# A change to a kernel

A Trainium2 kernel in raw Bass. Each change is traced through the code before it is run; then its result is given, and at the end why.

## The inputs

From the reference program:

~~~python
D_MODEL = 1024
BATCH = 1
SEQ = 256
DEPTH = 2
N_MIXERS = 4
RMS_EPS = 1e-6
D_FF = ((8 * D_MODEL // 3 + 255) // 256) * 256
DA_HEAD_DIM = 64
DA_HEADS = D_MODEL // (2 * DA_HEAD_DIM)
DA_QBLOCK = 128
RT_HEADS = 4
RT_KEY_DIM = D_MODEL // RT_HEADS
RT_VAL_DIM = 2 * RT_KEY_DIM
RT_CHUNK = 128
SG_WIDTH = 3 * D_MODEL
SG_GROUPS = 8
SG_CHUNK = 128
LRU_WIDTH = ((4 * D_MODEL // 3 + 255) // 256) * 256
LRU_BLOCK = 128
LRU_BLOCKS = LRU_WIDTH // LRU_BLOCK
CONV_WIDTH = 4
RG_C = 8.0
DEPTH_2 = 1
CHUNK = 64
N_PAST_CHUNKS = 8
BAND = (N_PAST_CHUNKS + 1) * CHUNK
ATT_HEADS = 8
ATT_HEAD_DIM = 64
ATT_WIDTH = ATT_HEADS * ATT_HEAD_DIM
MAX_REL = 256
N_REL = 2 * MAX_REL + 1
DN_HEADS = 4
DN_HEAD_DIM = 128
DN_WIDTH = DN_HEADS * DN_HEAD_DIM
CONV_K = 4
D_FF_2 = 4 * D_MODEL
EPS = 1e-6
SPLITS = [ATT_WIDTH, 2 * ATT_WIDTH, 3 * ATT_WIDTH,
          3 * ATT_WIDTH + 3 * DN_WIDTH,
          3 * ATT_WIDTH + 4 * DN_WIDTH,
          3 * ATT_WIDTH + 4 * DN_WIDTH + DN_HEADS]
def setup_inputs(seed=0):
    out = dict(first_inputs(seed))
    for name, value in second_inputs(seed + 1).items():
        if name != "x":
            out[name + "_2"] = value
    return out
def setup_inputs(seed=0):
    import zlib
    import numpy as np
    out = dict(_drawn_inputs(seed))
    spreads = {}
    factors = {'ffn1_norm': 2.981,
     'ffn2_norm': 4.856,
     'da_q_gain': 2.907,
     'da_k_gain': 2.851,
     'da_subln': 3.195,
     'rt_subln': 32.218,
     'att_q_gain_2': 3.797,
     'att_k_gain_2': 3.771,
     'att_out_gain_2': 21.867,
     'dn_out_gain_2': 32.512,
     'rel_bias_2': 7.787,
     'dn_a_log_2': 5.125,
     'ffn_norm_gain_2': 8.0}
    for name, (base, spread) in spreads.items():
        noise = np.random.default_rng([zlib.crc32(name.encode()), seed]).standard_normal(out[name].shape)
        drawn = base * np.exp(spread * noise) if base else spread * noise
        out[name] = __import__('jax').numpy.asarray(drawn.astype(out[name].dtype))
    for name, factor in factors.items():
        out[name] = (out[name] * factor).astype(out[name].dtype)
    return out
~~~

## The kernel

This version passes the check below. Parts that the changes do not touch are left out, as marked.

~~~python
from contextlib import ExitStack
import numpy as np
import concourse.bass as bass
from concourse import mybir
ALU = mybir.AluOpType
ACT = mybir.ActivationFunctionType
AX_X = mybir.AxisListType.X
F32 = mybir.dt.float32
F32R = mybir.dt.float32r
P = 128
T = 256
D = 1024
KD = D // P
EPS = 1e-6
RING = 3
BLOCK = 2048
FF = 2816
FFC = FF // 256
DA_H, DA_DH = 8, 64
LAM_INIT = 0.8 - 0.6 * float(np.exp(-0.3 * 0))
RT_H, RT_DK, RT_DV = 4, 256, 512
AT_H, AT_DH, N_REL, MAX_REL = 8, 64, 513, 256
CHUNK = 64
DN_H, DN_D, CONV_K = 4, 128, 4
# ... lines 25 to 28 left out
C_IDENT = 0
# ... lines 30 to 35 left out
def constants():
# ... lines 37 to 45 left out
    for n in range(LEVELS):
        half = 1 << n
# ... lines 48 to 60 left out
def first_then_second_block(nc, A, out):
    ctx = ExitStack()
    with ctx:
        def sb(name, shape, dt=F32):
            return ctx.enter_context(nc.sbuf_tensor(name, shape, dt))
        def sem(name):
            return ctx.enter_context(nc.semaphore(name))
        raw = sb("raw", [P, RING, BLOCK])
        w_hi = sb("w_hi", [P, RING, BLOCK], F32R)
        w_lo = sb("w_lo", [P, RING, BLOCK], F32R)
        x = sb("x", [P, 2, D])
# ... lines 72 to 78 stand in the diff
        hid = sb("hid", [P, 2, 512])
        square = hid[:, :, :].rearrange("p t n -> p (t n)")
        hT_hi = sb("hT_hi", [P, 4, T], F32R)
        hT_lo = sb("hT_lo", [P, 4, T], F32R)
        ident_r = hT_lo[:, 0, 0:P]
        diag_bias = hT_hi[:, :, :].rearrange("p a (b n) -> p (a b) n", b=2)
        table = sb("table", [P, C_END])
        room = sb("room", [P, 2 * 6144])
        rstd_row = room[:, 2 * 6144 - T:2 * 6144]
# ... lines 88 to 93 stand in the diff
        out_scale = sb("out_scale", [P, 2])
        neghalf = sb("neghalf", [P, 64])
        da_gain = sb("da_gain", [P, 2])
        lam_exp = sb("lam_exp", [P, 4])
# ... lines 98 to 113 left out
        da_proj, at = carve(0, 2, 3072)
        prob, at = carve(at, 2, 2, 384)
        prob1, at = carve(at, 384)
        mixed, at = carve(at, 2, 384)
        mixT, at = carve(at, 384)
        head_out, at = carve(at, 2, P)
        da_lam, at = carve(at, 4, DA_DH)
        lam_prod, at = carve(at, 2, DA_DH)
        subln, at = carve(at, P)
        rt_q, at = carve(0, 2, D)
        rt_k, at = carve(at, 2, D)
        rt_v, at = carve(at, 2, RT_H * RT_DV)
        rt_g, at = carve(at, 2, RT_H * RT_DV)
# ... lines 127 to 136 left out
        mx_dn, at = carve(0, 3, 2, 512)
        mx_gate, at = carve(at, 2, 512)
        mx_att, at = carve(at, 3, 2, 512)
        free = at
        conv_in, at = carve(at, 12, CONV_K - 1 + T)
        conv_v, at = carve(at, 4, T)
# ... lines 143 to 151 left out
        def flat(ap):
            return ap.rearrange("p a b -> p (a b)")
# ... lines 154 to 158 left out
        dn_XT = by_pair(flat(conv_v)[:, 0:512])
        dn_LT = by_pair(xg[:, 0, 0:512])
        dn_exprow = by_pair(xg[:, 1, :])
        dn_Y = by_pair(flat(dn_khT)[:, 0:512])
        dn_val = by_pair(room[:, free:free + 1024])
        dn_kcT = [by_pair(room[:, free + 2048 + c * 512:free + 2560 + c * 512]) for c in range(2)]
        dn_state, dn_vnew = [xg[:, 0, 0:512], flat(kT[:, 4:6, :])], xg[:, 0, 512:1024]
        dn_y = room[:, 0:1024].rearrange("p (t n) -> p t n", t=2)
        sq8 = by_pair(square)
# ... lines 168 to 176 stand in the diff
        att_gain = sb("att_gain", [P, 2])
        tail_w = sb("tail_w", [P, KD, 8])
        tail_hi = sb("tail_hi", [P, KD, 8], F32R)
# ... lines 180 to 189 left out
        bank = [ctx.enter_context(nc.psum_tensor(f"bank{i}", [P, 512], F32)) for i in range(8)]
        ident = table[:, C_IDENT:C_IDENT + P]
        raw_full = [sem(f"raw_full{s}") for s in range(RING)]
        hi_ready = sem("hi_ready")
# ... lines 194 to 208 stand in the diff
        ss_ready = sem("ss_ready")
        rstd_ready = sem("rstd_ready")
        pool_chain = sem("pool_chain")
# ... lines 212 to 228 left out
        qk_sumsq = sem("qk_sumsq")
# ... lines 230 to 336 left out
        first = {}
        total = 0
        PHASES = [("ffn0", FFN_BLOCKS), ("da_in", 12), ("da_out", 4), ("ffn1", FFN_BLOCKS),
                  ("ffn2", FFN_BLOCKS), ("rt_in", 24), ("rt_out", 8), ("ffn3", FFN_BLOCKS),
                  ("mix_in", 14), ("mix_out", 4), ("ff2", 4 * FF2C)]
        for name, blocks in PHASES:
            first[name] = total
# ... lines 344 to 359 stand in the diff
                    if a not in ("da_in", "rt_in", "mix_in")]
        level = [table[:, C_LEVEL + n * CHUNK:C_LEVEL + n * CHUNK + CHUNK].unsqueeze(1).to_broadcast([P, 8, CHUNK])
                 for n in range(LEVELS)]
# ... lines 363 to 374 left out
        def _(sp):
            def claim(n, turns):
                sp.wait_ge(lo_ready, n + 1 + RING * turns)
            def load_in_pair(n, w, j, c, turns=0):
                claim(n, turns)
                rows = w.rearrange("(j k p) n -> j p k n", k=4, p=P)[j]
                dst = raw[:, n % RING, :].rearrange("p (k h n) -> p k h n", k=4, h=2)
                for h in range(2):
                    sp.dma_start(dst[:, :, h, :], rows[:, :, bass.ds(c * 256 + h * FF, 256)])\
                        .then_inc(raw_full[n % RING], 16)
            def load_in(n, w, j, col, turns=0):
                claim(n, turns)
                rows = w.rearrange("(j k p) n -> j p k n", k=4, p=P)[j]
                dst = raw[:, n % RING, :].rearrange("p (k n) -> p k n", k=4)
                for h in range(2):
                    sp.dma_start(dst[:, 2 * h:2 * h + 2, :], rows[:, 2 * h:2 * h + 2, bass.ds(col, 512)])\
                        .then_inc(raw_full[n % RING], 16)
            def load_out(n, w, r, turns=0):
                claim(n, turns)
# ... lines 394 to 404 stand in the diff
                ks = slice(2 * kh, 2 * kh + 2)
                for h in range(2):
                    sp.dma_start(dst[:, ks, h, :], rows[:, ks, h * FF:h * FF + 256])\
                        .then_inc(raw_full[0] if kh else raw_half, 16)
            def ffn(f, n0, first_loaded=False):
# ... lines 410 to 412 left out
                with sp.Fori(0, FFC - 1) as i:
# ... lines 414 to 426 left out
            def ff2(n0):
# ... lines 428 to 441 left out
            def load_da():
                for s, name in enumerate(("da_q_gain", "da_k_gain")):
                    for m in range(2):
                        sp.dma_start(da_gain[m * DA_DH:(m + 1) * DA_DH, s:s + 1],
                                      A[name].rearrange("a d -> d a")).then_inc(da_small, 16)
                sp.dma_start(da_lam[:, :, :], A["da_lambda"][0].partition_broadcast(P)).then_inc(da_small, 16)
                sp.dma_start(subln[:, :], A["da_subln"][0].partition_broadcast(P)).then_inc(da_small, 16)
                sp.dma_start(bias[:, :, :].rearrange("p h n -> p (h n)"), A["c_alibi"]).then_inc(bias_full, 16)
            def load_mix():
                w = A["w_in_2"][0].rearrange("(k p) n -> p k n", p=P)
                sp.dma_start(tail_w[:, :, :], w[:, :, 3584:3592]).then_inc(mx_small, 16)
                for dst, src in ((a_log, A["dn_a_log_2"][0]), (dt_bias, A["dn_dt_bias_2"][0])):
                    sp.dma_start(dst[:, :], src.partition_broadcast(P)).then_inc(mx_small, 16)
                for s, name in enumerate(("att_q_gain_2", "att_k_gain_2")):
                    for m in range(2):
                        sp.dma_start(att_gain[m * AT_DH:(m + 1) * AT_DH, s:s + 1],
                                      A[name].rearrange("a d -> d a")).then_inc(mx_small, 16)
            for q in range(4):
                t, cols = q % 2, slice(q // 2 * 512, q // 2 * 512 + 512)
                sp.dma_start(piece(x, q), A["x"][0, t * P:t * P + P, cols]).then_inc(x_full[q], 16)
                if q == 1:
# ... lines 463 to 485 stand in the diff
            ff2(first["ff2"])
            sp.wait_ge(x_stored, 64)
        @block.scalar
        def _(act):
            def split(n, turns=0):
                act.wait_ge(raw_full[n % RING], 32 * (n // RING + 1) + 32 * turns)
                used(act, n - RING, turns)
                act.activation(w_hi[:, n % RING, :], raw[:, n % RING, :], ACT.Copy).then_inc(hi_ready, 1)
            def norm(g, n=None):
                def squares(t):
                    if g:
                        act.wait_ge(resid_done, 4 * (g - 1) + t + 3)
                    if 2 * g + t:
# ... lines 499 to 537 stand in the diff
                act.activation(dst, bank[at + b][:, T:2 * T], ACT.Copy).then_inc(cross_ready, 1)
            def ffn(f, n0):
                cb = FFC * f
                def silu(c, i=0, at=4):
                    for b in range(4):
# ... lines 543 to 550 left out
                        else:
                            dst = (relu, relu, hid)[b][:, 0, b % 2 * T:b % 2 * T + T]
                            cross_terms(b, at, 3 * (cb + c) + b + 1 + 3 * i, dst)
                def turn(c, i=0, at=0):
                    act.wait_ge(hid_ready, 2 * (cb + c + 1) + 2 * i)
                    if at == 0:
                        used(act, n0 + 1, i)
                    act.activation(flat(hT_hi[:, at:at + 2, :]), hid[:, 0, :], ACT.Copy).then_inc(ht_hi_ready, 1)
                def row():
                    act.wait_ge(row_psum, f + 1)
                    act.activation(rstd_row, bank[4][:, 0:T], ACT.Copy).then_inc(row_ready, 1)
# ... lines 562 to 580 left out
            def ff2(n0):
                def take(c, n_j1, i=0, turns=0, at=4):
                    for b in range(4):
                        dst = relu[:, b // 2, b % 2 * T:b % 2 * T + T]
# ... lines 585 to 591 left out
                def turn(c, n, b, i=0, turns=0):
                    act.wait_ge(hid_ready, 88 + 4 * c + 2 * b + 2 + 4 * i)
                    used(act, n + b, turns)
                    act.activation(flat(hT_hi[:, 2 * b:2 * b + 2, :]), relu[:, b, :], ACT.Copy).then_inc(ht_hi_ready, 1)
# ... lines 596 to 622 left out
            def da():
# ... lines 624 to 632 left out
                def turned_q(c):
                    act.wait_ge(qk_turned, 2 * c + 1)
                    act.activation(qT[:, 2 * c:2 * c + 2, :].rearrange("p h n -> p (h n)"), bank[(6, 0, 0, 2)[c]][:, :], ACT.Copy,
                                   scale=da_gain[:, 0:1]).then_inc(qT_ready, 1)
                def exponentials(i, m):
# ... lines 638 to 640 left out
                    for b in range(2):
                        cols = slice(0, P) if b == 0 else slice(P, 384)
                        act.activation(prob[:, i % 2, m, cols], bank[6 + m][:, cols], ACT.Exp,
                                       bias=neg_max[:, i % 2, 2 * m + b:2 * m + b + 1],
                                       accum_out=p_sum[:, i % 2, 2 * m + b:2 * m + b + 1])\
# ... lines 646 to 651 left out
                def out_squares(h):
                    act.wait_ge(o_psum, h + 1)
                    for t in range(2):
# ... lines 655 to 658 left out
                        act.activation(square[:, 0:P], bank[5][:, t * P:t * P + P], ACT.Square,
                                       accum_out=head_ss[:, t:t + 1]).then_inc(o_sumsq, 1)
# ... lines 661 to 717 left out
            def rt():
                n0, n1 = first["rt_in"], first["rt_out"]
                def turned_y(h):
                    dst, _, at = rt_yT[h]
                    for t in range(2):
                        act.wait_ge(yT_psum, 2 * h + t + 1)
                        act.activation(dst[:, at:at + 4, t * P:t * P + P], by_four(bank[(6 if h else 0) + t][:, :]),
                                       ACT.Copy).then_inc(yT_hi, 1)
# ... lines 726 to 732 stand in the diff
                    if m:
                        split(n0 + 2 * m + 2)
                    if m in (6, 7):
                        for c in range(2 * (m - 6), 2 * (m - 6) + 2):
                            act.wait_ge(qk_turned, 8 + 2 * c + 1)
                            act.activation(qT[:, 2 * c:2 * c + 2, :].rearrange("p h n -> p (h n)"), bank[6][:, :],
                                           ACT.Copy).then_inc(qT_ready, 1)
# ... lines 740 to 743 left out
                    if m >= 8:
                        h = m - 8
                        act.wait_ge(o_psum, 8 + h + 1)
                        for t in range(2):
# ... lines 748 to 750 left out
                            act.activation(square[:, t * 512:t * 512 + 512], bank[4 + t][:, :], ACT.Square,
                                           accum_out=head_ss[:, t:t + 1]).then_inc(o_sumsq, 1)
# ... lines 753 to 758 left out
            def mix():
# ... lines 760 to 772 left out
                def silu(s):
                    act.wait_ge(mx_conv, 12 * s + 12)
                    act.activation(flat(conv_out[s]), flat(conv_out[s]), ACT.Silu).then_inc(mx_silu, 1)
# ... lines 776 to 780 left out
                def squares(s):
                    if s:
                        act.wait_ge(mx_dnss, 1)
                    act.wait_ge(mx_tok, 2 * s + 2)
                    act.activation(flat(sq8), flat(dn_tok[s]), ACT.Square).then_inc(mx_dnsq, 1)
                def probabilities(i):
# ... lines 787 to 789 left out
                    for b in range(2):
                        cols = slice(0, P) if b == 0 else slice(P, 384)
# ... lines 792 to 794 left out
                def turned_probabilities(h):
# ... lines 796 to 798 left out
                    act.activation(probT, bank[2][:, 0:384], ACT.Copy).then_inc(mx_PT, 1)
                def turned_output(p, b):
                    for t in range(2):
                        act.wait_ge(yT_psum, 8 + 2 * p + t + 1)
                        act.activation(xT_hi[:, 4 * p:4 * p + 4, t * P:t * P + P], by_four(bank[b + t][:, :]), ACT.Copy)\
                            .then_inc(yT_hi, 1)
                act.wait_ge(rt_decayed, 2 * RT_H)
# ... lines 806 to 812 stand in the diff
                act.dma_start(dn_gain, A["dn_out_gain_2"][0].partition_broadcast(P)).then_inc(mx_small, 16)
                act.dma_start(out_gain, A["att_out_gain_2"][0].partition_broadcast(P)).then_inc(mx_small, 16)
                dst = [mx_dn[:, m, :, :] for m in range(3)] + [mx_att[:, m, :, :] for m in range(3)] + [mx_gate]
                def read(m):
                    read_chunk(n0, 18, m, dst[m], ACT.Silu if m == 6 else ACT.Copy, mx_pair[m])
                for m in range(3):
# ... lines 819 to 821 left out
                    if m == 0:
                        act.wait_ge(mx_small, MX_SMALL)
                        act.activation(tail_hi[:, :, :], tail_w[:, :, :], ACT.Copy).then_inc(mx_tail_hi, 1)
                    read(m)
                act.wait_ge(mx_tail, 1)
                act.activation(tail_row, bank[6][0:8, 0:T], ACT.Copy).then_inc(mx_tail_sb, 1)
# ... lines 828 to 833 left out
                act.activation(conv_w[:, :], bank[7][:, 0:48], ACT.Copy).then_inc(mx_convw, 1)
                act.wait_ge(mx_convw, 1)
                act.wait_ge(mx_abs, 1)
                act.activation(ez, uu, ACT.Exp, scale=-1.0).then_inc(mx_exp, 1)
# ... lines 838 to 886 left out
                for n in range(1, LEVELS):
                    act.wait_ge(mx_Y, n)
                    act.activation(flat(dn_Y), bank[4][:, :], ACT.Copy).then_inc(mx_Ysb, 1)
# ... lines 890 to 895 left out
                for b in (1, 0):
                    if b == 0:
                        act.wait_ge(mx_vnew, 1)
                    act.activation(flat(quarter(dn_val, b)), bank[4 + b][:, :], ACT.Copy).then_inc(mx_valsb, 1)
# ... lines 900 to 908 left out
                act.activation(square[:, 0:512], bank[4][:, :], ACT.Square).then_inc(mx_osq, 1)
                turned_output(0, 0)
                act.wait_ge(mx_O, 4)
                act.activation(square[:, 512:1024], bank[5][:, :], ACT.Square).then_inc(mx_osq, 1)
                turned_output(1, 6)
                split(n1 + 3)
# ... lines 915 to 938 stand in the diff
                act.dma_start(out[0].rearrange("(t p) d -> p t d", p=P)[:, q % 2, q // 2 * 512:q // 2 * 512 + 512],
                              piece(x, q)).then_inc(x_stored, 16)
        @block.gpsimd
        def _(pool):
# ... lines 943 to 947 left out
            def norm(g):
                pool.wait_ge(ss_ready, 2 * (g + 1))
                link(pool.tensor_scalar(meansq[:, :], sumsq[:, :], 1.0 / D, EPS, ALU.mult, ALU.add))
                pool.tensor_tensor(rstd[:, :], meansq[:, :], neghalf[:, 0:2], ALU.pow).then_inc(rstd_ready, 1)
                if g in (0, 2, 3, 5):
                    pool.wait_ge(rstd_ready, g + 1)
                    pool.tensor_scalar(out_scale[:, :], rstd[:, :], 0.5, None, ALU.mult).then_inc(scale_ready, 1)
                elif g == 7:
                    pool.wait_ge(rstd_ready, g + 1)
                    pool.tensor_tensor(out_scale[:, :], rstd[:, :], rstd[:, :], ALU.mult).then_inc(scale_ready, 1)
            def split(n):
                pool.wait_ge(lo_ready, RING + n)
                pool.wait_ge(hi_ready, n + 1)
                pool.tensor_tensor(w_lo[:, n % RING, :], raw[:, n % RING, :], w_hi[:, n % RING, :].bitcast(F32),
                                   ALU.subtract).then_inc(lo_ready, 1)
# ... lines 963 to 1081 left out
        def _(dve):
# ... lines 1083 to 1091 left out
            def split(n, turns=0):
                dve.wait_ge(hi_ready, n + 1 + RING * turns)
                dve.tensor_tensor(w_lo[:, n % RING, :], raw[:, n % RING, :], w_hi[:, n % RING, :].bitcast(F32),
                                  ALU.subtract).then_inc(lo_ready, 1)
            def ff2(n0):
                def square_relu(c, i=0, at=4):
                    done = 4 * (44 + c) + 4 * i
# ... lines 1099 to 1104 left out
                def turn(c, b, i=0):
                    dve.wait_ge(ht_hi_ready, 44 + 2 * c + b + 1 + 2 * i)
                    dve.tensor_tensor(flat(hT_lo[:, 2 * b:2 * b + 2, :]), relu[:, b, :],
                                      flat(hT_hi[:, 2 * b:2 * b + 2, :]).bitcast(F32), ALU.subtract)\
                        .then_inc(ht_lo_ready, 1)
# ... lines 1110 to 1124 left out
                for b in range(2):
                    turn(FF2C - 1, b)
            def residual(phase, q, scale):
                if q < 3:
                    dve.wait_ge(acc_done, 3 * phase + q + 1)
                else:
                    used(dve, last_out[phase])
                if scale is None and q == 0:
                    dve.wait_ge(scale_ready, SCALES[phase])
                factor = out_scale[:, q % 2:q % 2 + 1] if scale is None else scale
                dve.scalar_tensor_tensor(piece(x, q), bank[q][:, :], factor, piece(x, q), ALU.mult, ALU.add)\
# ... lines 1136 to 1192 stand in the diff
            def ffn(f, n0):
                cb = FFC * f
                def hidden(c, i=0, at=4):
                    done = 4 * (cb + c) + 4 * i
                    cols = [slice(0, T), slice(T, 2 * T)]
                    for b in range(2):
                        whole(relu[:, 1, cols[b]], at, b, relu[:, 0, cols[b]], done + b + 1)
                    if at == 0:
                        dve.wait_ge(row_ready, f + 1)
                    dve.wait_ge(in_taken, done + 2)
# ... lines 1203 to 1205 left out
                    for b in range(2):
# ... lines 1207 to 1209 left out
                        dve.wait_ge(in_taken, done + b + 3)
                        dve.tensor_tensor(hid[:, 0, cols[b]], hid[:, 1, cols[b]], relu[:, 0, cols[b]], ALU.mult)\
                            .then_inc(hid_ready, 1)
                def turn(c, i=0, at=0):
                    dve.wait_ge(ht_hi_ready, cb + c + 1 + i)
                    dve.tensor_tensor(flat(hT_lo[:, at:at + 2, :]), hid[:, 0, :],
                                      flat(hT_hi[:, at:at + 2, :]).bitcast(F32), ALU.subtract).then_inc(ht_lo_ready, 1)
# ... lines 1217 to 1232 left out
            def da():
# ... lines 1234 to 1252 left out
                def mix_maps(h):
# ... lines 1254 to 1258 left out
                    for b in range(2):
                        cols = slice(0, P) if b == 0 else slice(P, 384)
# ... lines 1261 to 1264 left out
                    for b in range(2):
                        cols = slice(0, P) if b == 0 else slice(P, 384)
# ... lines 1267 to 1384 left out
            def mix():
# ... lines 1386 to 1605 left out
                for t in range(2):
                    dve.tensor_tensor(by_four(dn_y[:, t, :]), by_four(bank[4 + t][:, :]), wide(dn_rstd[:, 0, 4 * t:4 * t + 4]),
# ... lines 1608 to 1611 left out
                split(n1 + 3)
                split(n1 + 4)
            dve.sem_inc(lo_ready, RING)
# ... lines 1615 to 1629 stand in the diff
        @block.tensor
        def _(pe):
            def split_product(dst, lT_hi, lT_lo, r_hi, r_lo, start, stop):
                pe.matmul(dst, lT_hi, r_hi, start=start, stop=False)
                pe.matmul(dst, lT_hi, r_lo, start=False, stop=False)
# ... lines 1635 to 1656 stand in the diff
                        mm.then_inc(done, 1)
                mm.then_inc(wt_used, 1)
            def out_block(n, lhs, k0, start, stop, turns=0, norm=None, accs=range(4)):
                wait_block(n, turns)
                hi = w_hi[:, n % RING, :].rearrange("p (k n) -> p k n", k=2)
                lo = w_lo[:, n % RING, :].rearrange("p (k n) -> p k n", k=2)
                for q in accs:
                    if q == 3 and norm is not None:
                        turn(norm, 0)
                    tok = slice(q % 2 * P, q % 2 * P + P)
                    cols = slice(q // 2 * 512, q // 2 * 512 + 512)
                    for k in range(2):
                        mm = split_product(bank[q][:, :], lhs[0][:, k0 + k, tok], lhs[1][:, k0 + k, tok],
                                           hi[:, k, cols], lo[:, k, cols], start and k == 0, stop and k == 1)
                    if stop and q < 3:
                        mm.then_inc(acc_done, 1)
                    elif q == 3:
                        mm.then_inc(wt_used, 1)
# ... lines 1675 to 1712 stand in the diff
                    if j == 1 and b < 3:
                        mm.then_inc(in_done, 1)
                    if row is not None and b == 1:
                        pe.wait_ge(rstd_ready, norm + 1)
                        for t in range(2):
                            tr = pe.matmul(bank[4][:, t * P:t * P + P], rstd[:, t:t + 1].to_broadcast([P, P]), ident,
                                           start=t == 0, stop=t == 1)
                        tr.then_inc(row_psum, 1)
# ... lines 1721 to 1728 stand in the diff
                        pe.wait_ge(lo_half, 1)
                    for b in range(4):
                        cols = slice(b * P, b * P + P)
                        for k in (2 * kh, 2 * kh + 1):
                            pe.matmul(bank[b][:, :], hi[:, k, cols], flat(xT[:, k, :, :]), start=k == 0, stop=False)
                            mm = pe.matmul(bank[b][:, T:2 * T], lo[:, k, cols], xT_hi[:, k, :], start=False, stop=False)
# ... lines 1735 to 1755 left out
            def ff2(n0):
# ... lines 1757 to 1787 left out
            def da():
                n0 = first["da_in"]
                both = ident_r.unsqueeze(1).to_broadcast([P, 2, P])
                def out_part(h, q):
# ... lines 1792 to 1798 left out
                    cols = slice(h % 2 * D + q // 2 * 512, h % 2 * D + q // 2 * 512 + 512)
                    tok = slice(q % 2 * P, q % 2 * P + P)
# ... lines 1801 to 1806 left out
                def half_block(u, t):
# ... lines 1808 to 1815 left out
                    hi, lo = by_four(w_hi[:, n % RING, :]), by_four(w_lo[:, n % RING, :])
                    tok = slice(t * P, t * P + P)
# ... lines 1818 to 1989 left out
            def mix():
# ... lines 1991 to 2150 left out
                for s in range(2):
                    pe.wait_ge(mx_dnn, s + 1)
                    for t in range(2):
                        for h in range(4):
                            tr = pe.transpose(bank[4 + s * 2 + t][:, h * P:h * P + P], dn_tok[s][:, 4 * t + h, :], ident)
# ... lines 2156 to 2161 left out
                for b, rhs in ((4, dn_khT), (7, dn_qhT)):
                    for u in range(8):
                        for r in halves:
                            tok = slice(u // 4 * P + r.start, u // 4 * P + r.stop)
# ... lines 2166 to 2221 left out
                out_block(n1 + 1, (xT_hi, xT_lo), 2, False, False, accs=(1, 2, 3))
                pe.wait_ge(yT_lo, 8 + 4)
                out_block(n1 + 2, (xT_hi, xT_lo), 4, False, False)
                out_block(n1 + 3, (xT_hi, xT_lo), 6, False, True, norm=7)
            pe.sem_inc(wt_used, RING)
            def keep_busy(count):
                for _ in range(count):
                    pe.matmul(bank[0][0:64, 0:64], neghalf[:, :], neghalf[:, :], start=True, stop=True)
# ... lines 2230 to 2239 stand in the diff
            ffn(2, first["ffn2"])
            rt()
            ffn(3, first["ffn3"])
            mix()
            ff2(first["ff2"])
USED = ["x", "ffn1_norm", "ffn1_w_in", "ffn1_w_out", "mix_norm", "ffn2_norm", "ffn2_w_in", "ffn2_w_out",
        "da_w_in", "da_q_gain", "da_k_gain", "da_lambda", "da_subln", "da_w_out", "rt_w_in", "rt_subln",
        "rt_w_out", "mix_norm_gain_2", "w_in_2", "att_q_gain_2", "att_k_gain_2", "rel_bias_2",
        "att_out_gain_2", "dn_conv_w_2", "dn_a_log_2", "dn_dt_bias_2", "dn_out_gain_2", "w_out_2",
        "ffn_norm_gain_2", "w_ff1_2", "w_ff2_2"]
def program(nc, shapes):
    A = {}
    for name, (shape, dtype) in shapes.items():
        A[name] = nc.dram_tensor(f"in_{name}", shape, dtype, kind="ExternalInput").ap()
# ... lines 2254 to 2263 left out
~~~

## The check

Each version is built for the chip and then run in the instruction-level simulator with its race detector on. The run must end, and the outputs must be finite and agree with the reference within bounds. A version can fail by a data race, a semaphore race, a deadlock, NaN or inf, wrong values, a read of memory that it has not written, or a refusal by the build. The simulator fills memory that was never written with NaN and refuses most reads of bytes that still belong to an earlier tile. The race detector takes semaphore waits and drains, with what follows from them, as order. Queue order serves between TensorE's matmuls and transposes, except in the row-tile case below; on another engine it does not order a compute instruction's write after an earlier compute instruction's read, whatever the distance. It also counts as data races, when nothing orders them, two engines on one PSUM bank and 32-partition quadrant, reads included; two matmuls from different row tiles of one tiling mode into one bank and quadrant; and two Pool instructions in which different Q7 cores both read or both write the same 16 partitions, the cores being counted from each operand's start partition. A wait on an engine's compute instruction covers its earlier compute instructions. Most reads of SBUF or PSUM bytes last written under another tensor's name are refused, padding included.

## Change 1, to the kernel above

~~~diff
--- before.py
+++ after.py
@@ -72,7 +72,7 @@
         xg = sb("xg", [P, 2, D])
         xT = sb("xT", [P, KD, 2, T], F32R)
         xT_hi, xT_lo = xT[:, :, 0, :], xT[:, :, 1, :]
-        gains = sb("gains", [P, 2, D])
+        late = sb("late", [P, 768])
         with nc.sbuf_tensor("relu", [P, 2, 512], F32) as relu:
             pass
         off_bias = sb("off_bias", [P, 8, P], F32R)
@@ -88,6 +88,7 @@
         qT = sb("qT", [P, 8, T])
         kT = sb("kT", [P, 8, T])
         bias = sb("bias", [P, 8, T])
+        gain_cols = sb("gain_cols", [P, 64])
         sumsq = sb("sumsq", [P, 2])
         meansq = sb("meansq", [P, 2])
         rstd = sb("rstd", [P, 2])
@@ -168,9 +169,10 @@
         dn_MT = [by_pair(square[:, 0:512]), by_pair(square[:, 512:1024])]
         halves = [slice(0, CHUNK), slice(CHUNK, P)]
         att_y = mx_att[:, 0, :, :]
-        out_gain = gains[:, 0, 0:512]
-        conv_row = gains[0:CONV_K * 12, 0, 512:640]
-        dn_gain = gains[:, 0, 640:768]
+        out_gain = late[:, 0:512]
+        conv_row = late[0:CONV_K * 12, 512:640]
+        dn_gain = late[:, 640:768]
+        gain_rows = late[0:64, 0:P]
         conv_w = sb("conv_w", [P, CONV_K * 12])
         a_log = sb("a_log", [P, DN_H])
         dt_bias = sb("dt_bias", [P, DN_H])
@@ -194,15 +196,15 @@
         lo_ready = sem("lo_ready")
         wt_used = sem("wt_used")
         x_full = [sem(f"x_full{q}") for q in range(4)]
-        gain0_full = [sem("gain0_full0"), sem("gain0_full1")]
         raw_half = sem("raw_half")
         hi_half = sem("hi_half")
         lo_half = sem("lo_half")
         table_full = sem("table_full")
         gain_full = [sem("gain_full0"), sem("gain_full1")]
+        gain_psum = sem("gain_psum")
+        gain_ready = sem("gain_ready")
         acc_done = sem("acc_done")
         resid_done = sem("resid_done")
-        xg_ready = sem("xg_ready")
         xt_psum = sem("xt_psum")
         xt_hi_ready = sem("xt_hi_ready")
         xt_lo_ready = sem("xt_lo_ready")
@@ -344,16 +346,16 @@
             total += blocks
         ffn_weights = [(A["ffn1_w_in"][0], A["ffn1_w_out"][0]), (A["ffn2_w_in"][0], A["ffn2_w_out"][0]),
                        (A["ffn1_w_in"][1], A["ffn1_w_out"][1]), (A["ffn2_w_in"][1], A["ffn2_w_out"][1])]
-        norm_gains = [A["ffn1_norm"][0], A["mix_norm"][0], A["ffn2_norm"][0], A["ffn1_norm"][1],
-                      A["mix_norm"][1], A["ffn2_norm"][1], A["mix_norm_gain_2"][0],
-                      A["ffn_norm_gain_2"][0]]
+        GAIN_ROW = {0: 0, 3: 8, 1: 16, 4: 24, 2: 32, 5: 40, 6: 48, 7: 56}
         NORM_OF = {"ffn0": 0, "da_in": 1, "ffn1": 2, "ffn2": 3, "rt_in": 4, "ffn3": 5, "mix_in": 6, "ff2": 7}
         PROJ_NORM = {0: 1, 6: 4, 18: 6}
         SCALES = {0: 1, 2: 2, 3: 3, 5: 4, 7: 5}
         def piece(tensor, q):
             return tensor[:, q % 2, (q // 2) * 512:(q // 2) * 512 + 512]
-        def turned(tensor, q):
-            return tensor[:, 4 * (q // 2):4 * (q // 2) + 4, (q % 2) * P:(q % 2) * P + P]
+        def gain_of(g, k):
+            return gain_cols[:, GAIN_ROW[g] + k:GAIN_ROW[g] + k + 1]
+        def turned_x(k):
+            return bank[4 + k // 4 * 2 + k % 2][:, k % 4 // 2 * T:k % 4 // 2 * T + T]
         def by_four(ap):
             return ap.rearrange("p (k n) -> p k n", k=4)
         last_out = [first[a] + b - 1 for a, b in PHASES
@@ -394,11 +396,6 @@
                 for h in range(2):
                     sp.dma_start(raw[:, n % RING, h * D:(h + 1) * D], w[bass.ds(r * 256 + h * P, P), :])\
                         .then_inc(raw_full[n % RING], 16)
-            def load_gain(g):
-                if g >= 2:
-                    sp.wait_ge(xg_ready, 4 * (g - 1))
-                sp.dma_start(gains[:, g % 2, :], norm_gains[g].partition_broadcast(P))\
-                    .then_inc(gain_full[g % 2], 16)
             def load_first_half(kh):
                 rows = ffn_weights[0][0].rearrange("(j k p) n -> j p k n", k=4, p=P)[0]
                 dst = raw[:, 0, :].rearrange("p (k h n) -> p k h n", k=4, h=2)
@@ -463,23 +460,16 @@
                     load_first_half(0)
             load_first_half(1)
             ffn(0, first["ffn0"], first_loaded=True)
-            load_gain(1)
             load_da()
-            load_gain(2)
             for u in range(12):
                 load_in(first["da_in"] + u, A["da_w_in"][0], u % 2, da_cols[u // 2])
             out_blocks(first["da_out"], A["da_w_out"][0], 4)
-            load_gain(3)
             ffn(1, first["ffn1"])
-            load_gain(4)
             ffn(2, first["ffn2"])
             load_mix()
-            load_gain(5)
             project(first["rt_in"], A["rt_w_in"][0], 12)
             out_blocks(first["rt_out"], A["rt_w_out"][0], 8)
-            load_gain(6)
             ffn(3, first["ffn3"])
-            load_gain(7)
             for u in range(14):
                 load_in(first["mix_in"] + u, A["w_in_2"][0], u % 2, (1536, 2048, 2560, 0, 512, 1024, 3072)[u // 2])
             out_blocks(first["mix_out"], A["w_out_2"][0], 4)
@@ -499,39 +489,34 @@
                         act.wait_ge(ss_ready, 2 * g + t)
                     act.activation(square[:, :], x[:, t, :], ACT.Square, accum_out=sumsq[:, t:t + 1])\
                         .then_inc(ss_ready, 1)
-                def split_first():
-                    for kh, (full, count, done) in enumerate(((raw_half, 32, hi_half), (raw_full[0], 32, hi_ready))):
-                        act.wait_ge(full, count)
-                        at = slice(kh * 1024, kh * 1024 + 1024)
-                        act.activation(w_hi[:, 0, at], raw[:, 0, at], ACT.Copy).then_inc(done, 1)
-                for q in range(4):
-                    act.wait_ge(xt_psum, 4 * g + q + 1)
-                    act.activation(turned(xT_hi, q), by_four(bank[4 + q][:, :]), ACT.Copy)\
-                        .then_inc(xt_hi_ready, 1)
-                    if q >= 2 and g:
-                        squares(q - 2)
-                    if q == 2 and g:
-                        split(n + 2)
-                    if q == 1 and not g:
-                        split_first()
+                def split_half(n, kh):
+                    act.wait_ge(raw_full[n] if n or kh else raw_half, 32)
+                    at = slice(kh * 1024, kh * 1024 + 1024)
+                    act.activation(w_hi[:, n, at], raw[:, n, at], ACT.Copy).then_inc(hi_ready if kh else hi_half, 1)
+                def hi(half):
+                    for k in range(4 * half, 4 * half + 4):
+                        act.wait_ge(xt_psum, 4 * g + 2 * half + k % 2 + 1)
+                        if k % 4 >= 2:
+                            act.wait_ge(xt_lo_ready, 8 * g + k - 1)
+                        act.activation(xT_hi[:, k, :], turned_x(k), ACT.Copy, scale=gain_of(g, k)).then_inc(xt_hi_ready, 1)
                 if g == 0:
-                    split(1)
+                    act.wait_ge(gain_ready, 1)
+                    hi(0)
+                    split_half(0, 0)
+                    hi(1)
+                    split_half(0, 1)
+                    split_half(1, 0)
+                    split_half(1, 1)
                     for q in range(4):
                         act.wait_ge(x_full[q], 16)
                     squares(0)
                     squares(1)
-            def norm_whole(g, n):
-                def squares(t):
-                    act.wait_ge(resid_done, 4 * (g - 1) + t + 3)
-                    act.wait_ge(ss_ready, 2 * g + t)
-                    act.activation(square[:, :], x[:, t, :], ACT.Square, accum_out=sumsq[:, t:t + 1])\
-                        .then_inc(ss_ready, 1)
-                for q in range(4):
-                    act.wait_ge(xt_psum, 4 * g + q + 1)
-                    act.activation(turned(xT_hi, q), by_four(bank[4 + q][:, :]), ACT.Copy)\
-                        .then_inc(xt_hi_ready, 1)
-                    if q in (1, 2):
-                        squares(q - 1)
+                    return
+                act.wait_ge(gain_ready, 2)
+                hi(0)
+                squares(0)
+                squares(1)
+                hi(1)
                 split(n + 2)
             def cross_terms(b, at, ready, dst):
                 act.wait_ge(in_done, ready)
@@ -726,7 +711,7 @@
                 act.wait_ge(scores_ready, 2 * DA_H)
                 act.dma_start(bias[:, 0:RT_H, :].rearrange("p h n -> p (h n)"), A["c_decay"]).then_inc(rt_small, 16)
                 norm(4, n0)
-                act.wait_ge(xt_psum, 4 * 5)
+                act.wait_ge(qk_sumsq, 8)
                 act.dma_start(xg[:, :, :], A["rt_subln"][0].rearrange("(a h) v -> a (h v)", a=2).partition_broadcast(P))\
                     .then_inc(rt_small, 16)
                 for m in range(12):
@@ -806,7 +791,8 @@
                 act.dma_start(bias[:, :, :], bass.AP(A["rel_bias_2"].tensor, MAX_REL - (P - 1), [[1, P], [N_REL, AT_H], [1, T]]))\
                     .then_inc(mx_bias, 16)
                 norm(6, n0)
-                act.wait_ge(xg_ready, 28)
+                act.wait_ge(gain_psum, 2)
+                act.wait_ge(resid_done, 24)
                 act.dma_start(flip, A["c_flip"]).then_inc(mx_small, 16)
                 act.dma_start(conv_row, A["dn_conv_w_2"][0].rearrange("j (c p) -> (j c) p", p=P))\
                     .then_inc(mx_small, 16)
@@ -915,24 +901,27 @@
                 split(n1 + 4)
                 split(n1 + 5)
             act.sem_inc(proj_read, 6)
-            act.dma_start(gains[:, 0, 0:512], norm_gains[0][0:512].partition_broadcast(P)).then_inc(gain0_full[0], 16)
+            by_row = lambda ap: ap.rearrange("l (k p) -> (l k) p", p=P)
             act.dma_start(ident, A["c_table"][:, C_IDENT:C_IDENT + P]).then_inc(table_full, 16)
-            act.dma_start(gains[:, 0, 512:D], norm_gains[0][512:D].partition_broadcast(P)).then_inc(gain0_full[1], 16)
+            for at, name, part in ((0, "ffn1_norm", 0), (16, "mix_norm", 0), (32, "ffn2_norm", 1),
+                                   (48, "mix_norm_gain_2", 1), (56, "ffn_norm_gain_2", 1)):
+                rows = by_row(A[name])
+                act.dma_start(gain_rows[at:at + rows.shape[0], :], rows).then_inc(gain_full[part], 16)
             act.wait_ge(pool_chain, 1)
             act.activation(lam[:, :], neghalf[:, 0:1], ACT.Silu)
             norm(0)
             act.dma_start(table[:, P:], A["c_table"][:, P:]).then_inc(table_full, 16)
             ffn(0, first["ffn0"])
             da()
-            norm_whole(2, first["ffn1"])
+            norm(2, first["ffn1"])
             ffn(1, first["ffn1"])
-            norm_whole(3, first["ffn2"])
+            norm(3, first["ffn2"])
             ffn(2, first["ffn2"])
             rt()
-            norm_whole(5, first["ffn3"])
+            norm(5, first["ffn3"])
             ffn(3, first["ffn3"])
             mix()
-            norm_whole(7, first["ff2"])
+            norm(7, first["ff2"])
             ff2(first["ff2"])
             for q in range(4):
                 act.wait_ge(resid_done, 4 * (len(last_out) - 1) + q + 1)
@@ -1136,57 +1125,36 @@
                     .then_inc(resid_done, 1)
                 dve.wait_ge(resid_done, 4 * phase + q + 1)
             def norm(g, scale=None, n=None):
-                def lo(q):
-                    dve.wait_ge(xt_hi_ready, 4 * g + q + 1)
-                    dve.tensor_tensor(turned(xT_lo, q), by_four(bank[4 + q][:, :]), turned(xT_hi, q).bitcast(F32),
-                                      ALU.subtract).then_inc(xt_lo_ready, 1)
-                if g:
-                    dve.wait_ge(gain_full[g % 2], 16 * ((g + 1) // 2))
-                for q in range(4):
-                    if g:
-                        residual(g - 1, q, scale)
-                    else:
-                        dve.wait_ge(x_full[q], 16)
-                        dve.wait_ge(gain0_full[q // 2], 16)
-                    gain = gains[:, g % 2, q // 2 * 512:q // 2 * 512 + 512]
-                    dve.tensor_tensor(piece(xg, q), piece(x, q), gain, ALU.mult)\
-                        .then_inc(xg_ready, 1)
-                    if q >= 1 and g:
-                        lo(q - 1)
-                    if q == 2 and g:
-                        split(n)
-                if g:
-                    lo(3)
-                else:
-                    for q in range(4):
-                        lo(q)
-                        if q == 1:
-                            for kh, (ready, done) in enumerate(((hi_half, lo_half), (hi_ready, lo_ready))):
-                                dve.wait_ge(ready, 1)
-                                at = slice(kh * 1024, kh * 1024 + 1024)
-                                dve.tensor_tensor(w_lo[:, 0, at], raw[:, 0, at], w_hi[:, 0, at].bitcast(F32),
-                                                  ALU.subtract).then_inc(done, 1)
-                        if q == 3:
-                            split(1)
-            def norm_whole(g, scale, n):
-                def gained(q):
-                    residual(g - 1, q, scale)
-                    gain = gains[:, g % 2, q // 2 * 512:q // 2 * 512 + 512]
-                    dve.tensor_tensor(piece(xg, q), piece(x, q), gain, ALU.mult).then_inc(xg_ready, 1)
-                def lo(q):
-                    dve.wait_ge(xt_hi_ready, 4 * g + q + 1)
-                    dve.tensor_tensor(turned(xT_lo, q), by_four(bank[4 + q][:, :]), turned(xT_hi, q).bitcast(F32),
-                                      ALU.subtract).then_inc(xt_lo_ready, 1)
-                dve.wait_ge(gain_full[g % 2], 16 * ((g + 1) // 2))
-                gained(0)
-                gained(1)
+                def lo(half):
+                    for k in range(4 * half, 4 * half + 4):
+                        dve.wait_ge(xt_hi_ready, 8 * g + k + 1)
+                        dve.scalar_tensor_tensor(xT_lo[:, k, :], turned_x(k), gain_of(g, k), xT_hi[:, k, :].bitcast(F32),
+                                                 ALU.mult, ALU.subtract).then_inc(xt_lo_ready, 1)
+                def split_half(n, kh):
+                    dve.wait_ge(hi_ready if kh else hi_half, n + 1)
+                    at = slice(kh * 1024, kh * 1024 + 1024)
+                    dve.tensor_tensor(w_lo[:, n, at], raw[:, n, at], w_hi[:, n, at].bitcast(F32), ALU.subtract)\
+                        .then_inc(lo_ready if kh else lo_half, 1)
+                if g == 0:
+                    for part in range(2):
+                        dve.wait_ge(gain_psum, part + 1)
+                        cols = slice(32 * part, 32 * part + 32)
+                        dve.tensor_copy(gain_cols[:, cols], bank[3 - part][:, cols]).then_inc(gain_ready, 1)
+                    dve.wait_ge(gain_ready, 2)
+                    lo(0)
+                    split_half(0, 0)
+                    lo(1)
+                    split_half(0, 1)
+                    split_half(1, 0)
+                    split_half(1, 1)
+                    return
+                residual(g - 1, 0, scale)
+                residual(g - 1, 1, scale)
+                residual(g - 1, 2, scale)
                 lo(0)
-                gained(2)
+                residual(g - 1, 3, scale)
+                split(n)
                 lo(1)
-                gained(3)
-                lo(2)
-                split(n)
-                lo(3)
             def whole(dst, at, b, cross, count):
                 dve.wait_ge(cross_ready, count)
                 dve.tensor_tensor(dst, bank[at + b][:, 0:T], cross, ALU.add).then_inc(in_taken, 1)
@@ -1615,15 +1583,15 @@
             norm(0)
             ffn(0, first["ffn0"])
             da()
-            norm_whole(2, 1.0, first["ffn1"] + 1)
+            norm(2, 1.0, first["ffn1"] + 1)
             ffn(1, first["ffn1"])
-            norm_whole(3, None, first["ffn2"] + 1)
+            norm(3, None, first["ffn2"] + 1)
             ffn(2, first["ffn2"])
             rt()
-            norm_whole(5, 1.0, first["ffn3"] + 1)
+            norm(5, 1.0, first["ffn3"] + 1)
             ffn(3, first["ffn3"])
             mix()
-            norm_whole(7, 1.0, first["ff2"] + 1)
+            norm(7, 1.0, first["ff2"] + 1)
             ff2(first["ff2"])
             for q in range(4):
                 residual(len(last_out) - 1, q, None)
@@ -1635,22 +1603,27 @@
                 return pe.matmul(dst, lT_lo, r_hi, start=False, stop=stop)
             def wait_block(n, turns):
                 pe.wait_ge(lo_ready, n + 1 + RING + RING * turns)
-            def turn(g, q):
-                pe.wait_ge(xg_ready, 4 * g + q + 1)
-                for k in range(4):
-                    at = (q // 2) * 512 + k * P
-                    tr = pe.transpose(bank[4 + q][:, k * P:k * P + P], xg[:, q % 2, at:at + P], ident)
-                tr.then_inc(xt_psum, 1)
+            def turn(g, half):
+                for q in (2 * half, 2 * half + 1):
+                    if g:
+                        pe.wait_ge(resid_done, 4 * (g - 1) + q + 1)
+                    else:
+                        pe.wait_ge(x_full[q], 16)
+                for odd in range(2):
+                    for k in (4 * half + odd, 4 * half + odd + 2):
+                        for t in range(2):
+                            tr = pe.transpose(turned_x(k)[:, t * P:t * P + P], x[:, t, k * P:k * P + P], ident)
+                    tr.then_inc(xt_psum, 1)
             def in_block(n, j, banks, turns=0, norm=None, done=None):
                 wait_block(n, turns)
                 hi, lo = by_four(w_hi[:, n % RING, :]), by_four(w_lo[:, n % RING, :])
                 for t in range(2):
-                    if norm is not None:
-                        if norm and 2 * j + t < 3:
-                            turn(norm, 2 * j + t + 1)
-                        pe.wait_ge(xt_lo_ready, 4 * norm + 2 * j + t + 1)
+                    if norm is not None and j == 0 and t == 1:
+                        turn(norm, 1)
                     tok = slice(t * P, t * P + P)
                     for k in range(4):
+                        if norm is not None and t == 0:
+                            pe.wait_ge(xt_lo_ready, 8 * norm + 4 * j + k + 1)
                         mm = split_product(bank[banks + t][:, :], xT_hi[:, 4 * j + k, tok], xT_lo[:, 4 * j + k, tok],
                                            hi[:, k, :], lo[:, k, :], j == 0 and k == 0, j == 1 and k == 3)
                     if j == 1 and t == 0:
@@ -1675,38 +1648,24 @@
             def whole_block(n, j, at, turns=0, norm=None, free=None, row=None):
                 wait_block(n, turns)
                 hi, lo = by_four(w_hi[:, n % RING, :]), by_four(w_lo[:, n % RING, :])
-                def products(b, tok=None):
+                def products(b):
                     cols, dst = slice(b * P, b * P + P), bank[at + b]
-                    half = slice(0, T) if tok is None else slice(tok * P, tok * P + P)
-                    if tok is None:
-                        out, cross = dst[:, :], dst[:, T:2 * T]
-                    else:
-                        out = dst[:, :].rearrange("p (s n) -> p s n", s=2)[:, :, half]
-                        cross = dst[:, T + half.start:T + half.stop]
                     def upper(k):
-                        mov = flat(xT[:, 4 * j + k, :, :]) if tok is None else xT[:, 4 * j + k, :, half]
-                        return pe.matmul(out, hi[:, k, cols], mov, start=j == 0 and k == 0 and not tok,
+                        if norm is not None and b == 0:
+                            pe.wait_ge(xt_lo_ready, 8 * norm + 4 * j + k + 1)
+                        return pe.matmul(dst[:, :], hi[:, k, cols], flat(xT[:, 4 * j + k, :, :]), start=j == 0 and k == 0,
                                          stop=j == 1 and k == 3)
                     def lower(k):
-                        return pe.matmul(cross, lo[:, k, cols], xT_hi[:, 4 * j + k, half], start=False, stop=False)
+                        if norm is not None and b == 0 and j:
+                            pe.wait_ge(xt_lo_ready, 8 * norm + 4 * j + k + 1)
+                        return pe.matmul(dst[:, T:2 * T], lo[:, k, cols], xT_hi[:, 4 * j + k, :], start=False, stop=False)
                     for part in ((upper, lower) if j == 0 else (lower, upper)):
                         for k in range(4):
                             mm = part(k)
                     return mm
-                blocks = range(4)
-                if norm and j == 0:
-                    turn(norm, 1)
-                    for t in range(2):
-                        pe.wait_ge(xt_lo_ready, 4 * norm + t + 1)
-                        for b in range(2):
-                            products(b, t)
-                            if b == 0:
-                                turn(norm, 2 + t)
-                    blocks = range(2, 4)
-                    pe.wait_ge(resid_done, 4 * norm)
-                elif norm is not None:
-                    pe.wait_ge(xt_lo_ready, 4 * norm + 2 * j + 2)
-                for b in blocks:
+                for b in range(4):
+                    if norm is not None and j == 0 and b == 2:
+                        turn(norm, 1)
                     if free is not None and j == 0:
                         pe.wait_ge(in_taken, free + b + 1)
                     mm = products(b)
@@ -1721,8 +1680,9 @@
                 mm.then_inc(wt_used, 1)
             def first_block():
                 hi, lo = by_four(w_hi[:, 0, :]), by_four(w_lo[:, 0, :])
-                pe.wait_ge(xt_lo_ready, 2)
+                pe.wait_ge(gain_ready, 2)
                 for kh in range(2):
+                    pe.wait_ge(xt_lo_ready, 2 * kh + 2)
                     if kh:
                         wait_block(0, 0)
                     else:
@@ -2230,10 +2190,12 @@
             pe.wait_ge(pool_chain, 1)
             keep_busy(14)
             pe.wait_ge(table_full, 16)
-            for q in range(4):
-                turn(0, q)
-                if q % 2:
-                    keep_busy(5)
+            for part in range(2):
+                pe.wait_ge(gain_full[part], (32, 48)[part])
+                rows = slice(32 * part, 32 * part + 32)
+                pe.transpose(bank[3 - part][:, rows], gain_rows[rows, :], ident[rows, rows]).then_inc(gain_psum, 1)
+                turn(0, part)
+                keep_busy((8, 3)[part])
             ffn(0, first["ffn0"])
             da()
             ffn(1, first["ffn1"])
~~~

### Trace

1. Hunks in order.
- `gains` [P,2,D] becomes `late` [P,768]. New `gain_cols` [P,64].
- `out_gain`, `conv_row` and `dn_gain` move into `late`. `gain_rows = late[0:64, 0:P]` aliases `out_gain`.
- Semaphores `gain0_full` and `xg_ready` go; `gain_psum` and `gain_ready` come.
- `GAIN_ROW`, `gain_of`, and `turned_x(k)` into banks 4 to 7.
- SP: `load_gain` removed.
- ACT `norm`: eight scaled copies; `split_half` on slots 0 and 1; `norm_whole` removed.
- ACT `rt` and `mix`: waits before the DMAs replaced.
- ACT start: five gain DMAs on `gain_full[0/1]`.
- DVE `norm`: `lo` by k, gain copies out of banks 3 and 2, `split_half`.
- PE: `turn` reads `x` directly; `in_block`, `whole_block` and `first_block` waits; gain transposes at the start.

2. Bank map. `turned_x(k)` gives k=0..3 to banks 4,5,4,5 with columns 0,0,T,T, and k=4..7 to banks 6,7,6,7. In `turn`, `odd=0` fills the even bank and increments `xt_psum`, then `odd=1` fills the odd bank. That is four increments a norm. ACT waits `4g + 2*half + k%2 + 1`, which matches. For k=2, ACT waits `xt_lo_ready >= 8g+1`, so DVE's read of bank 4 for k=0 is done. For k=3 it waits 8g+2, for k=6 8g+5, for k=7 8g+6. DVE `lo` k waits `xt_hi_ready >= 8g+k+1`. The two readers alternate correctly on each bank.

3. Gain rows. `ffn1_norm` fills rows 0-15, `mix_norm` 16-31, `ffn2_norm` 32-47, and the last two 48-55 and 56-63. The old list maps g0→0, g1→16, g2→32, g3→8, g4→24, g5→40, g6→48, g7→56, which equals `GAIN_ROW`. Part 0 has two DMAs (32) and part 1 has three (48); both waits are full totals. The transposes read partitions 0-31 and 32-63, which are different row tiles, and write banks 3 and 2, so they do not share a bank. DVE copies the same columns after `gain_psum`. `first_block` writes banks 0-3 after `gain_ready >= 2`. `keep_busy` touches bank 0 only. At g=0, `hi(1)` reads `gain_cols` columns 4-7, covered by `gain_ready >= 1`.

4. Row-tile question at the start. The gain transposes use 32 rows, and `keep_busy` uses all 128 rows into bank 0. `first_block` later writes banks 2 and 3 with 128 rows, ordered through `gain_ready`. Closed.

5. Deadlock at g=0? DVE waits `gain_psum >= 2` before `lo(0)`. PE issues the second gain transpose after `turn(0,0)` and `keep_busy`, which wait only on `x_full`. ACT's `hi(0)` at k=2 waits for DVE, which is released by PE. No cycle there.

6. `hi_half` and `lo_half` now count to 2, because `split_half(1,0)` increments them again. ACT order is `(0,0)`→`hi_half` 1, `(0,1)`→`hi_ready` 1, `(1,0)`→`hi_half` 2, `(1,1)`→`hi_ready` 2. DVE waits n+1, which agrees. PE waits `lo_half >= 1`; both increments come from DVE in order. `lo_ready` reaches RING+2 as before. Slot 1 waits `raw_full[1] >= 32`, the old `split(1)` value, and `split_half(1,1)` repeats that wait. Counts are intact.

7. `first_block` waits `xt_lo_ready >= 2kh+2` for k in (2kh, 2kh+1), which is correct. Block j=1 needs `xT` k=4..7. If it runs through `whole_block` with `norm=0`, it waits 4+k+1. The call sits in left-out lines. `norm is not None and j == 0 and b == 2` would turn again if a j=0 call had `norm=0`, but `first_block` takes that place.

8. `turn(norm, 0)` sits in `out_block` at `q == 3`, before the q=3 products. It now waits `resid_done >= 4(g-1)+1` and `+2`. These need `acc_done` for q=0 and q=1, which are already issued. It writes banks 4 and 5, where the old turn wrote only bank 4. Is the last reader of bank 5 ordered before it? For g=7, ACT's square of bank 5 precedes `turned_output(1, 6)`, and PE waits `yT_lo >= 12`, which follows from `yT_hi`. DVE's `dn_y` read feeds those transposes. For the ffn phases, the final `out_block` consumes `hT`, which derives from `hidden`, the reader of banks 4-7. `row()` reads bank 4 and is waited on through `row_ready`. For `da` and `rt`, the lines are left out.

9. Deadlock for g≥1? DVE order is residual 0,1,2, `lo(0)`, residual 3, `split(n)`, `lo(1)`. ACT order is `hi(0)`, `squares(0)`, `squares(1)`, `hi(1)`, split. PE order is `turn` half 0, q=3 products (`wt_used`), then the next block with `wait_block(n0)`. `lo(0)` needs only `hi(0)`. Residual 3 needs `wt_used`, which PE gives without waiting on DVE. `turn(norm,1)` waits `resid_done` +3 and +4, both before `lo(1)` in DVE order. DVE's `split(n)` with n = first+1 needs `hi_ready >= first+2`. ACT issued that split before the norm, since its own next one is `split(n+2)`. Block n0's low split also precedes the norm, as it did in the old order. No cycle is found.

10. Do the new j=0 products overwrite accumulators too early? In `whole_block` with `at=0`, `products(0)` writes bank 0 with `start`, and `products(1)` writes bank 1. Residuals 0 and 1 read those banks, and `turn(g,0)` waited on both. Banks 2 and 3 are written after `turn(norm,1)` at b=2, which waits `resid_done >= 4g`. This replaces the removed `pe.wait_ge(resid_done, 4 * norm)`. In `in_block`, t=0 writes `bank[banks]` and t=1 follows the turn. With `banks=0` both are covered; its value is in left-out lines.

11. Write after read on `xT_hi`. ACT `hi(0)` writes `xT_hi[:, 0:4, :]` over all tokens after `xt_psum >= 4g+1`, and that turn is issued before the q=3 products. For g=7, those products read `xT[:, 6+k, tok]` with `k0=6`, which is disjoint from k=0..3. Earlier products are covered by the wait on the later transpose. `hi(1)` follows `turn(·,1)`, which is after q=3. For `rt_out`, `rt_yT[h]` is left out. If its last block reads `xT` 0..3 for tokens 128-255, the new full-width write would race where the old t=0 write did not. The same holds for `out_part` in `da`.

12. PE now reads `x`. The next residual write follows `acc_done`, a later PE increment, so it is ordered. `squares` keeps its `resid_done` and `ss_ready` waits. The `row` matmul into bank 4 at j=1, b=1 follows the `xt_lo_ready` waits up to 8g+8.

13. DMAs into `late`. `gain_psum >= 2` orders PE's reads of `gain_rows` before the overwrite, and all regions are under one tensor name. `resid_done >= 24` matches the old `xg_ready >= 28`. The `xg` DMA in `rt` waits `qk_sumsq >= 8`. Whether the total reaches 8, and whether it covers `da`'s use of `xg`, is in left-out lines. The removed gain multiplies no longer write `xg`, and any reader of it in `da` is also left out.

14. Legality. `lo` has one PSUM tensor, one SBUF tensor and a pointer scalar, and the SBUF operands start at partition 0. ACT Copy with a pointer scale starts at partition 0 and writes SBUF. The transpose operands both start at partition 32, which is a legal tile position. SBUF use shrinks by about 5 KiB.

15. Weighing. No printed line shows a fault. The riskiest new access is the full-width `hi(0)` write with the bank 5 transposes inside `out_block`. For the printed case these are closed by `k0=6` and `pe.wait_ge(yT_lo, 8 + 4)`. The remaining doubt lies in the left-out `da` and `rt` code. The forecast is a pass.

Verdict before the run: it passes the check (chance of passing: 62 in 100).

### Result

The version passed the check. It also gave the right result on a Trainium2 chip.

## Why change 1 passed

A near version failed with a data race:

~~~text
PsumBankConflict: PSUM bank conflict (core 0): Activation READ(bank4) and the earlier PE WRITE(bank4) both use PSUM bank 4, partitions 0-31, and nothing orders them: the earlier instruction is PE instruction #21 and engine Activation is only synchronized with PE instructions through #17.
Prior Instruction I-4212 :  PE Matmult out=[dt.float32@bank4_set+384:[[512, 128], [1, 128]]] in=[dt.float32@table_set:[[896, 128], [1, 128]], dt.float32@x_set+1280:[[2048, 128], [1, 128]]] start_tensor_calc=True stop_tensor_calc=True is_transpose=True tile_size=(128, 128) tile_position=(0, 0)  update:S[xt_psum]++1
[cut]
~~~

From that version to this one:

~~~diff
--- before.py
+++ after.py
@@ -496,5 +496,5 @@
                 def hi(half):
                     for k in range(4 * half, 4 * half + 4):
-                        act.wait_ge(xt_psum, 8 * g + k + 1)
+                        act.wait_ge(xt_psum, 4 * g + 2 * half + k % 2 + 1)
                         if k % 4 >= 2:
                             act.wait_ge(xt_lo_ready, 8 * g + k - 1)
@@ -1140,5 +1140,5 @@
                         dve.wait_ge(gain_psum, part + 1)
                         cols = slice(32 * part, 32 * part + 32)
-                        dve.tensor_copy(gain_cols[:, cols], bank[3][:, cols]).then_inc(gain_ready, 1)
+                        dve.tensor_copy(gain_cols[:, cols], bank[3 - part][:, cols]).then_inc(gain_ready, 1)
                     dve.wait_ge(gain_ready, 2)
                     lo(0)
@@ -1610,7 +1610,8 @@
                     else:
                         pe.wait_ge(x_full[q], 16)
-                for k in range(4 * half, 4 * half + 4):
-                    for t in range(2):
-                        tr = pe.transpose(turned_x(k)[:, t * P:t * P + P], x[:, t, k * P:k * P + P], ident)
+                for odd in range(2):
+                    for k in (4 * half + odd, 4 * half + odd + 2):
+                        for t in range(2):
+                            tr = pe.transpose(turned_x(k)[:, t * P:t * P + P], x[:, t, k * P:k * P + P], ident)
                     tr.then_inc(xt_psum, 1)
             def in_block(n, j, banks, turns=0, norm=None, done=None):
@@ -2193,5 +2194,5 @@
                 pe.wait_ge(gain_full[part], (32, 48)[part])
                 rows = slice(32 * part, 32 * part + 32)
-                pe.transpose(bank[3][:, rows], gain_rows[rows, :], ident[rows, rows]).then_inc(gain_psum, 1)
+                pe.transpose(bank[3 - part][:, rows], gain_rows[rows, :], ident[rows, rows]).then_inc(gain_psum, 1)
                 turn(0, part)
                 keep_busy((8, 3)[part])
~~~

The tightest spot is the new packing in `turned_x(k)`: k=0 and k=2 share bank 4, k=1 and k=3 share bank 5. A reader of k=0 must not start while TensorE still writes k=2. The deciding rule is in the message, and the Trainium skill, PSUM — Partial Sum Buffer, states it too: two engines on one bank and quadrant collide even at different columns, so the guard goes by bank.

The near version incremented `xt_psum` once per k and ACT waited `8 * g + k + 1`. Its copy of k=0 was released after two transposes, while the k=2 transposes into bank 4 were still unordered. The message fits: I-4212 writes `bank4_set+384` from `x_set+1280`. 384 = 256 + 128 and 1280 = 1024 + 2·128, so k=2, t=1. ACT is synchronized through #17 and the write is #21, the four transposes of k=1 and k=2 later. The reader is the k=0 copy in `hi(0)` of the first norm: the fourteen matmuls of `keep_busy(14)`, one gain transpose and the two transposes of k=0 end at #17, and the k=2 copy already waited for #21.

This version fills a whole bank (`for k in (4 * half + odd, 4 * half + odd + 2)`) before `tr.then_inc(xt_psum, 1)`, and ACT waits `4 * g + 2 * half + k % 2 + 1`. Every read then follows all four writes of its bank. The diff also moves the second gain transpose and its copy from bank 3 to bank 2; the message names bank 4 only, so that part is not the fault it reports. The chip run also gave the right result.

The trace in hindsight. The forecast was right. Step 2 decided it: one `xt_psum` increment per filled bank, matched by ACT's wait. Step 13 is false in "`resid_done >= 24` matches the old `xg_ready >= 28`": count 28 came from the multiply issued after DVE's wait on `resid_done` 24, so it was a later point. Step 9 is false in saying that PE gives `wt_used` "without waiting on DVE": `turn(norm, 0)` stands before the q=3 products and waits on `resid_done` for residuals 0 and 1. DVE issues those before residual 3, so there is still no cycle. Step 15 named the `hi(0)` write as riskiest, whereas the near run failed on step 2's lines. Steps 7, 8, 10, 11 and 13 rested on left-out lines. The pass settles those doubts for the checker, among them the `da` and `rt` uses of `xT` and `xg`, the value of `banks`, and the `qk_sumsq >= 8` wait.

To carry over. When a change packs several TensorE outputs into one PSUM bank, check that the increment a reader waits on comes after the last write into that bank and quadrant, not only after the write of the columns it reads, or that each later write there is itself ordered after that read.
